# A change to a kernel

A Trainium2 kernel in raw Bass. Each change is traced through the code before it is run; then its result is given, and at the end why.

## The inputs

From the reference program:

~~~python
D_MODEL = 1024
BATCH = 1
SEQ = 1024
DEPTH = 1
GRID_W = 64
CTX_LEN = 256
EPS = 1e-6
RET_HEADS = 4
RET_QK_DIM = 128
RET_V_DIM = 256
RET_QK_WIDTH = RET_HEADS * RET_QK_DIM
RET_V_WIDTH = RET_HEADS * RET_V_DIM
RET_CHUNK = 128
ROPE_BASE = 10000.0
HY_WIDTH = 512
HY_SHORT = 3
HY_POS_DIM = 33
HY_BANDS = (HY_POS_DIM - 1) // 2
HY_FFN = 64
HY_DECAY_TARGET = 1e-2
HY_FAST_PCT = 0.3
HY_SLOW_PCT = 1.5
N_GROUPS = 4
EXPERTS_PER_GROUP = 8
N_EXPERTS = N_GROUPS * EXPERTS_PER_GROUP
TOP_K = 2
EXPERT_HIDDEN = 512
MOE_BLOCK = 128
IN_WIDTH = 2 * RET_QK_WIDTH + 2 * RET_V_WIDTH + 3 * HY_WIDTH + 2 * D_MODEL
IN_SPLITS = (RET_QK_WIDTH, 2 * RET_QK_WIDTH, 2 * RET_QK_WIDTH + RET_V_WIDTH, 2 * RET_QK_WIDTH + 2 * RET_V_WIDTH, 2 * RET_QK_WIDTH + 2 * RET_V_WIDTH + 3 * HY_WIDTH, 2 * RET_QK_WIDTH + 2 * RET_V_WIDTH + 3 * HY_WIDTH + D_MODEL)
MLA_HEADS = 8
QK_NOPE = 64
QK_ROPE = 32
V_DIM = 64
Q_LORA = 384
KV_LORA = 256
Q_BLOCK = 128
MLA_OUT = MLA_HEADS * V_DIM
def setup_inputs(seed=0):
    out = dict(first_inputs(seed))
    for name, value in second_inputs(seed + 1).items():
        if name != "x":
            out[name + "_2"] = value
    return out
def setup_inputs(seed=0):
    import zlib
    import numpy as np
    out = dict(_drawn_inputs(seed))
    spreads = {}
    factors = {'hy_conv_b': 4.084,
     'hy_ffn_b1': 6.079,
     'hy_ffn_freq': 5.954,
     'hy_ffn_b2': 4.314,
     'router_group_b': 4.868,
     'router_expert_b': 4.748,
     'q_norm_g_2': 8.0,
     'kv_norm_g_2': 4.656,
     'k_k_2': 39.064,
     'k_a_2': 3.049,
     'lnx_g_2': 20.345,
     'lnx_b_2': 44.181,
     'gate_b_2': 6.03,
     'router_group_b_2': 12.191,
     'router_expert_b_2': 16.449,
     'norm_final_g_2': 7.869,
     'norm_ffn_g_2': 5.235}
    for name, (base, spread) in spreads.items():
        noise = np.random.default_rng([zlib.crc32(name.encode()), seed]).standard_normal(out[name].shape)
        drawn = base * np.exp(spread * noise) if base else spread * noise
        out[name] = jnp.asarray(drawn.astype(out[name].dtype))
    for name, factor in factors.items():
        out[name] = (out[name] * factor).astype(out[name].dtype)
    return out
~~~

## The kernel

This version passes the check below. Parts that the changes do not touch are left out, as marked.

~~~python
import concourse.bass as bass
from concourse import mybir
from contextlib import ExitStack
import numpy as np
F32 = mybir.dt.float32
I32 = mybir.dt.int32
U32 = mybir.dt.uint32
ALU = mybir.AluOpType
ACT = mybir.ActivationFunctionType
AXX = mybir.AxisListType.X
P = 128
D = 1024
KT = D // P
SEQ = 1024
CTX = 256
HALF = 512
# ... lines 17 to 19 left out
class Mem:
# ... lines 21 to 28 left out
    def sb(self, name, shape, dt=F32):
        return self.stack.enter_context(self.nc.sbuf_tensor(f"{self.phase}_{name}", shape, dt, side=self.side))
    def banks(self, count):
        return [self.stack.enter_context(self.nc.psum_tensor(f"{self.phase}_bank{n}", [P, HALF], F32))
                for n in range(count)]
    def sems(self, *names):
        new = [self.nc.alloc_semaphore(name=f"{self.phase}_{n}") for n in names]
        self.own.extend(new)
        return new
# ... lines 38 to 53 left out
def vec_places():
    places, group, row = {}, 0, 0
    for v in VECS:
        if v is None:
# ... lines 58 to 62 left out
PLACES, VGROUPS = vec_places()
def vec(cols, name, n=0):
    return cols[:, PLACES[name][0] + n:PLACES[name][0] + n + 1]
# ... lines 66 to 70 left out
def copy_aside(m, b, pairs, needed=0):
    asided, = m.sems("asided")
    @b.gpsimd
    def _(gp):
        for n, (dst, src) in enumerate(pairs):
            gp.dma_start(dst, src, allow_slow_non_contiguous=True).then_inc(asided, 16)
            if n >= needed - 1:
                gp.wait_ge(asided, 16 * (n + 1))
    return asided
class Chain:
    def __init__(self, eng, sem, i=None, per=0):
        self.eng, self.sem, self.i, self.per, self.n = eng, sem, i, per, 0
    def __call__(self, ins):
        self.n += 1
        ins.then_inc(self.sem, 1)
        self.eng.wait_ge(self.sem, self.n if self.i is None else self.i * self.per + self.n)
# ... lines 87 to 96 left out
def phase_values_gates(nc, w, xT, dsts, bb, wt, wfull, come, slab):
    M1, M2, M4, M7, M6, M5, M3 = range(1, 8)
    FOLDS, LAST_READ = 9, (1, 2, 6, 3, 8, 4, 9)
    W, GROUPS, ROUNDS = 256, 4, 2
    with Mem(nc, "vgproj") as m:
# ... lines 102 to 104 left out
        mm, made, sums, folded, shifted = m.sems("mm", "made", "sums", "folded", "shifted")
# ... lines 106 to 108 left out
        order = [(r, g, q) for r in range(ROUNDS) for g in range(GROUPS) for q in range(2)]
# ... lines 110 to 125 left out
        def _(pe):
            for n, (r, g, q) in enumerate(order):
# ... lines 128 to 151 left out
        def _(dve):
# ... lines 153 to 179 left out
            for n, (r, g, q) in enumerate(order):
# ... lines 181 to 185 left out
                fold = lambda x: FOLDS * n + x
                u0, u3, u2, u4 = u[:, 0, :], u[:, 1, :], out(1, 1), out(0, 1)
                bias, more = bb[:, c0:c0 + W], bb[:, c0 + W:c0 + 2 * W]
                dve.wait_ge(mm, at(M1))
                dve.tensor_tensor(u0, bank(0), bias, ALU.add).then_inc(folded, 1)
                dve.wait_ge(folded, fold(1))
# ... lines 192 to 195 left out
                dve.wait_ge(folded, fold(3))
                dve.tensor_tensor(u3, bank(5), u2, ALU.add).then_inc(folded, 1)
                dve.wait_ge(folded, fold(4))
                dve.tensor_tensor(u3, u3, more, ALU.add).then_inc(folded, 1)
                dve.wait_ge(folded, fold(5))
# ... lines 201 to 203 left out
                dve.wait_ge(folded, fold(7))
# ... lines 205 to 211 left out
RH = 4
RV = 256
KSCALE = 128 ** -0.5
def phase_context(nc, I, K, R, w_in, X, slab, asked):
    with Mem(nc, "context") as m:
# ... lines 217 to 225 left out
        bias = m.sb("bias", [P, 1536])
# ... lines 227 to 231 left out
        rooted, squared, inv, yok, turned, evac0, evac1 = m.sems("rooted", "squared", "inv", "yok", "turned", "evac0", "evac1")
# ... lines 233 to 235 left out
        scale, shift = lambda k: K.mod[:, 1, 0, k:k + 1], lambda k: K.mod[:, 1, 1, k:k + 1]
# ... lines 237 to 241 left out
        def _(sp):
# ... lines 243 to 249 left out
            sp.dma_start(bias[:, :], I["b_in"][:, 512:2048].to_broadcast([P, 1536])).then_inc(biased, 16)
# ... lines 251 to 254 left out
        def _(pe):
            for t in range(2):
                pe.wait_ge(yok, t + 1)
                for h in range(2):
                    for q in range(4):
                        last = pe.transpose(pair(t, h)[:, q * P:(q + 1) * P], ys[:, t, (4 * h + q) * P:(4 * h + q + 1) * P], K.ident[:, :])
                    last.then_inc(turned, 1)
# ... lines 262 to 280 left out
        def _(act):
# ... lines 282 to 284 left out
            for t in range(2):
                act.wait_ge(squared, t + 1)
                act.activation(ss[:, t, 1:2], ss[:, t, 0:1], ACT.Sqrt, scale=1.0 / D, bias=K.eps[:, 0:1]).then_inc(rooted, 1)
            for t in range(2):
                act.wait_ge(turned, 2 * t + 1)
                for k in range(4):
                    last = act.activation(hcT[:, k, tok(t)], pair(t, 0)[:, tok(k)], ACT.Identity, scale=scale(k), bias=shift(k))
# ... lines 292 to 295 left out
            act.activation(l1[:, :], e[:, :], ACT.Ln, bias=1.0).then_inc(ex, 1)
            act.wait_ge(lg, 1)
            for d in range(2):
                for h in range(RH):
                    last = act.activation(R.DC[:, d, h, :], cpos[:, d * 4:d * 4 + 4], ACT.Exp, scale=R.lg[:, d * RH + h:d * RH + h + 1])
            last.then_inc(ex, 1)
            for h in range(RH):
                for d in range(2):
                    if h:
                        act.wait_ge(chain, 2 + 3 * h)
                    act.activation(tmp[:, d, :], pos[:, 2 + d, :], ACT.Exp, scale=R.lg[:, d * RH + h:d * RH + h + 1]).then_inc(tt, 1)
                for d in range(2):
                    act.activation(R.DQ[:, h, d, :], pos[:, d, :], ACT.Exp, scale=R.lg[:, d * RH + h:d * RH + h + 1])
            for h in range(0, RH, 2):
# ... lines 310 to 312 left out
        def _(dve):
# ... lines 314 to 319 left out
            for t in range(2):
                dve.wait_ge(turned, 2 * t + 2)
# ... lines 322 to 330 left out
            for g in range(3):
                for t in range(2):
                    dve.wait_ge(done, g * 2 + t + 1)
                    dve.tensor_tensor(kv[:, t, g * HALF:(g + 1) * HALF], bk[g * 2 + t][:, :], bias[:, g * HALF:(g + 1) * HALF],
                                      ALU.add).then_inc(ev, 1)
                if g == 0:
                    dve.wait_ge(ex, 3)
                    dve.wait_ge(ev, 2)
                    for d in range(2):
                        for t in range(2):
                            for h in range(RH):
                                dve.tensor_scalar(kd[:, d, t, tok(h)], kv[:, t, tok(h)],
                                                  R.DC[:, d, h, 1 + t:2 + t], KSCALE, ALU.mult, ALU.mult).then_inc(kds, 1)
                if g == 1:
                    for h in range(RH):
                        for d in range(2):
                            dve.wait_ge(tt, 2 * h + d + 1)
                            then(dve.tensor_tensor(tmp[:, d, :], tmp[:, d, :], pos[:, 4 + d, :], ALU.mult))
                        then(dve.tensor_tensor(R.DT[:, h, :], tmp[:, 0, :], tmp[:, 1, :], ALU.add))
            for h in range(0, RH, 2):
                dve.wait_ge(done, stored(1, h))
                dve.tensor_copy(R.S0[:, 1, h:h + 2, :].rearrange("p h n -> p (h n)"), bk[2 + h // 2][:, :])
def phase_qk(nc, K, w, xT, qk, bcol, wt, ws, cs, come, wfull, slab, asked, aside):
# ... lines 354 to 360 stand in the diff
        b = m.block()
        order = [2 * p + n for p in range(NPAIRS) for n in (1, 0)]
        stored = lambda tile: 7 * (tile // 2) + (6 if tile % 2 else 7)
        @b.sync
        def _(sp):
            for p in range(2, NPAIRS):
                pairs.request(sp, w, p)
            for to, what, sem in asked:
                sp.dma_start(to, what).then_inc(sem, 16)
        @b.gpsimd
        def _(gp):
            gp.memset(sc[:, 0:1], 1.0).then_inc(scale_ok, 1)
            gp.memset(sc[:, 1:2], KSCALE).then_inc(scale_ok, 1)
            gp.dma_start(*aside, allow_slow_non_contiguous=True).then_inc(asided, 16)
            for p in range(NPAIRS):
                pairs.weight_sums(gp, p)
            gp.wait_ge(asided, 16)
        @b.tensor
        def _(pe):
            for p in range(NPAIRS):
                pairs.products(pe, p)
        @b.scalar
        def _(act):
# ... lines 384 to 412 stand in the diff
        qd = m.sb("qd", [P, 2, 2, SEQ])
        kn = m.sb("kn", [P, 2, NCH, P])
        on = m.sb("on", [P, NCH, RV])
        sc = m.sb("sc", [P, NCH, P])
        sq = m.sb("sq", [P, 2, RV])
        ss = m.sb("ss", [P, 3, NCH])
        bk = m.banks(8)
        (gated, qdone, kturn, kscaled, scored, masked, upd, stated, outd, ssum, rstd, normed, turned, stored, inv) = m.sems(
            "gated", "qdone", "kturn", "kscaled", "scored", "masked", "upd", "stated", "outd", "ssum", "rstd", "normed", "turned", "stored", "inv")
        b = m.block()
        chunk = lambda c: slice(c * P, (c + 1) * P)
        place = lambda n: slice(n * RV, (n + 1) * RV)
        value = lambda h, c: v[:, c, place(h)]
        update = lambda d, n: bk[4 * d + n // 2][:, place(n % 2)]
        chunk_of = lambda d, n: n if d == 0 else NCH - 1 - n
        state_at = {1: 0, 0: NCH}
        @b.tensor
        def _(pe):
            def scores(h):
                for c in (4, 5, 6, 7, 0, 1, 2, 3):
                    pe.transpose(bk[6 + c // 4][:, chunk(c % 4)], qk[:, 4 + h, chunk(c)], K.ident[:, :]).then_inc(kturn, 1)
                for c in range(NCH):
                    pe.matmul(bk[4 + c // 4][:, chunk(c % 4)], qk[:, 4 + h, chunk(c)], qk[:, h, chunk(c)], start=True, stop=True).then_inc(scored, 1)
            scores(0)
            for h in range(RH):
# ... lines 438 to 447 left out
                for c in range(NCH):
                    o = bk[c // 2][:, place(c % 2)]
                    pe.wait_ge(stated, 16 * h + 8 + min(c // 2 * 2 + 3, 8))
                    pe.matmul(o, sc[:, c, :], value(h, c), start=True, stop=False)
                    pe.matmul(o, qd[:, h % 2, 0, chunk(c)], st[:, 0, c, :], start=False, stop=False)
                    pe.matmul(o, qd[:, h % 2, 1, chunk(c)], st[:, 1, c, :], start=False, stop=True).then_inc(outd, 1)
                if h + 1 < RH:
                    scores(h + 1)
                for c in range(NCH):
                    pe.wait_ge(normed, NCH * h + c // 2 * 2 + 2)
                    for x in range(2):
                        pe.transpose(bk[c // 2][:, chunk(c % 2 * 2 + x)], on[:, c, chunk(x)], K.ident[:, :]).then_inc(turned, 1)
        @b.vector
        def _(dve):
            def queries(h):
                for d in range(2):
                    dve.tensor_tensor(qd[:, h % 2, d, :].rearrange("p (c n) -> p c n", n=P), qk[:, h, :].rearrange("p (c n) -> p c n", n=P),
                                      R.DQ[:, h:h + 1, d, :].to_broadcast([P, NCH, P]), ALU.mult).then_inc(qdone, 1)
            def masks(h):
                for x in range(2):
                    dve.wait_ge(scored, NCH * h + 4 * x + 4)
                    dve.tensor_tensor(sc[:, 4 * x:4 * x + 4, :], bk[4 + x][:, :].rearrange("p (c n) -> p c n", n=P),
# ... lines 470 to 472 left out
            for h in range(RH):
# ... lines 474 to 481 left out
                if h + 1 < RH:
# ... lines 483 to 487 left out
                if h:
                    dve.wait_ge(turned, 16 * h)
# ... lines 490 to 492 left out
                if h + 1 < RH:
                    masks(h + 1)
        @b.scalar
        def _(act):
# ... lines 497 to 504 left out
            for h in range(RH):
# ... lines 506 to 511 left out
                act.activation(ss[:, 1, :], ss[:, 0, :], ACT.Sqrt, scale=1.0 / RV, bias=K.eps[:, 0:1]).then_inc(rstd, 1)
                if h + 1 < RH:
                    keys(h + 1)
                for n in range(4):
                    act.wait_ge(turned, 16 * h + 4 * n + 4)
                    for x in range(2):
                        last = act.activation(qk[:, h + 4 * x, place(n)].rearrange("p (c n) -> p c n", c=2),
# ... lines 519 to 530 left out
def phase_front(nc, I, K, fl, rn, ring, F, src):
    NT = SEQ // P
    RING = len(ring)
    with Mem(nc, "front") as m:
# ... lines 535 to 557 left out
        loaded, zeroed, turned, cols_ok, silu_ok, ada_mm, ada_out, ada_cols = m.sems(
            "loaded", "zeroed", "turned", "cols_ok", "silu_ok", "ada_mm", "ada_out", "ada_cols")
# ... lines 560 to 595 left out
        def _(pe):
# ... lines 597 to 635 left out
            for g in range(VGROUPS):
                pe.transpose(cb[:, g * P:(g + 1) * P], rows[:, g, :], K.ident[:, :]).then_inc(turned, 1)
# ... lines 638 to 663 left out
        def _(act):
# ... lines 665 to 696 left out
            for j, name in enumerate(("c", "c_ctx")):
                r = PLACES[name][0]
                act.activation(cc[:, :, j], K.cols[:, r:r + 8], ACT.Silu).then_inc(silu_ok, 1)
# ... lines 700 to 719 left out
        def _(dve):
# ... lines 721 to 727 left out
            for n in range(2):
# ... lines 729 to 741 left out
                if n == 0:
                    dve.wait_ge(turned, VGROUPS)
                    dve.tensor_copy(K.cols[:, :], cb[:, 0:VGROUPS * P]).then_inc(cols_ok, 1)
# ... lines 745 to 763 left out
            cols = cb[:, VGROUPS * P:VGROUPS * P + 96].rearrange("p (n j) -> p n j", j=2)
            for n in (0, 24):
                last = dve.tensor_tensor(ada[:, n:n + 16, :], cols[:, n:n + 16, :],
                                         K.cols[:, at + n:at + n + 16].rearrange("p (n a) -> p n a", a=1).to_broadcast([P, 16, 2]), ALU.add)
            then(last)
            for out, vecname, sc, sh, j in ((0, "norm1_g", 1, 0, 0), (1, "norm1_g", 1, 0, 1), (2, "norm2_g", 4, 3, 0)):
                g = PLACES[vecname][0]
                dve.scalar_tensor_tensor(K.mod[:, out, 0, :], ada[:, sc * 8:sc * 8 + 8, j], 1.0,
                                         K.cols[:, g:g + 8], ALU.add, ALU.mult)
# ... lines 773 to 777 left out
def phase_forward_norm(nc, I, K, fl, F, he, ho, H, src, outT, aside, scale, shift):
    NT, XS, YS, SPARE = SEQ // P, 3, 3, 3
    with Mem(nc, "fwdnorm") as m:
        tab, x, full, xin = F.tab, F.x, F.full, F.xin
        odd = m.sb("odd", [P, 2, C])
        half = aside[:, 0:2, :].rearrange("p a (b n) -> p a b n", b=2)
        neg = aside[:, 2, :].rearrange("p (k a n) -> p k a n", k=2, a=4)
# ... lines 785 to 791 left out
        summed, rooted, inv, yok, turned = m.sems("summed", "rooted", "inv", "yok", "turned")
        b = m.block()
        tok = lambda t: slice(t * P, (t + 1) * P)
        GROUPS = ((((COS[0], 0, 0),), ((COS[1], 0, 2),)),
# ... lines 796 to 813 left out
        def _(pe):
            for j in range(8):
# ... lines 816 to 822 left out
                for h in range(2):
# ... lines 824 to 826 left out
                    for n, (a, of, r) in enumerate(terms):
# ... lines 828 to 836 left out
                    last.then_inc(turned, 1)
        @b.scalar
        def _(act):
            def squares(t):
# ... lines 841 to 845 left out
                act.activation(ss[:, t, 1:2], ss[:, t, 0:1], ACT.Sqrt, scale=1.0 / D, bias=K.eps[:, 0:1]).then_inc(rooted, 1)
# ... lines 847 to 849 left out
            for j in range(NT):
                act.wait_ge(turned, 2 * j + 1)
                for k in range(4):
                    last = act.activation(outT[:, k, tok(j)], nb[0][:, k * P:(k + 1) * P], ACT.Identity, scale=scale(k), bias=shift(k))
# ... lines 854 to 862 left out
        def _(dve):
# ... lines 864 to 866 left out
            def normed(t):
# ... lines 868 to 870 left out
                if t >= YS:
                    dve.wait_ge(turned, 2 * (t - YS) + 2)
# ... lines 873 to 880 left out
            for j in range(NT):
                if j + 2 < NT:
                    normed(j + 2)
                dve.wait_ge(turned, 2 * j + 2)
# ... lines 885 to 906 left out
def phase_convolve(nc, I, K, zn, H, prod, xc, hyT):
    SPLIT = 3 * P
    with Mem(nc, "conv") as m:
# ... lines 910 to 979 left out
        def _(act):
            for n in range(8):
# ... lines 982 to 985 left out
                if n == 3:
                    for c in range(4):
                        act.activation(diag[:, c, :], K.ident[:, :], ACT.Copy, scale=vec(K.cols, "hy_skip", c)).then_inc(diags, 1)
# ... lines 989 to 1031 left out
def phase_merge(nc, name, parts, K, mixedT, gate_w, gate_col, slab, ahead, came, late, crossed=False):
# ... lines 1033 to 1035 left out
    with Mem(nc, name) as m:
# ... lines 1037 to 1042 left out
        mm, asided, made, added, sums, copied, folded, ready, sig, prod, summed, lated = m.sems(
# ... lines 1044 to 1054 left out
        def request(sp, s, cols):
            for j in turn:
                k0, n, src, off = srcs[j]
                sp.dma_start(w[:, s, k0:k0 + n, :], src[:, :, cols(off)]).then_inc(full[s][j], 16)
                for c in (0, 64) if crossed and j == 2 else ():
                    sp.dma_start(w[c:c + 64, s, nk:nk + ka, :], wa[64 - c:128 - c, :, cols(0)]).then_inc(full[s][2], 16)
# ... lines 1061 to 1073 left out
        def _(gp):
            for to, what in ahead:
                gp.dma_start(to, what, allow_slow_non_contiguous=True).then_inc(asided, 16)
# ... lines 1077 to 1089 left out
        def _(pe):
            with pe.Fori(0, 4) as i:
                for s in range(2):
                    for n, (j, h) in enumerate(((2, 0), (3, 0), (3, 1), (2, 1))):
# ... lines 1094 to 1097 left out
                        if j == 3 and h == 0 and ahead:
                            pe.wait_ge(asided, 16 * len(ahead))
# ... lines 1100 to 1138 left out
        def _(act):
            act.sem_inc(sig, 4)
            with act.Fori(0, 4) as i:
                for s in range(2):
# ... lines 1143 to 1145 left out
                    for n, (g, h) in enumerate(((1, 1), (0, 0), (1, 0), (0, 1))):
                        hold(act, ready, i * 8 + (4 * s + n + 1))
                        act.activation(sg[:, g, h, :], sg[:, g, h, :], ACT.Sigmoid,
                                       bias=K.cols[:, bass.ds(i * 2 + (s + gate_col + 8 * g), 1)]).then_inc(sig, 1)
# ... lines 1150 to 1196 left out
def phase_mix_route(nc, name, I, K, X, w, wt, xT, mix_gate, scale, shift, rgw, rgb, rew, reb, T, y_dram, w1, w3, w2):
# ... lines 1198 to 1202 left out
    with Mem(nc, name) as m:
# ... lines 1204 to 1228 left out
        gt = m.sb("gt", [P, 2, HALF]) if mix_gate is not None else None
# ... lines 1230 to 1232 left out
        summed, rooted, inv, yok, turned, evac0, evac1 = m.sems("summed", "rooted", "inv", "yok", "turned", "evac0", "evac1")
# ... lines 1234 to 1239 left out
        def _(sp):
            def up_weights(n):
                for j, wj in enumerate((w1, w3)):
# ... lines 1243 to 1271 left out
        def _(pe):
# ... lines 1273 to 1289 left out
            def turn(t):
                pe.wait_ge(yok, t + 1)
                for h in range(2):
# ... lines 1293 to 1296 left out
                    last.then_inc(turned, 1)
# ... lines 1298 to 1319 left out
        def _(act):
            for i in range(1, NT + 2):
                if i - 1 < NT:
# ... lines 1323 to 1328 left out
                    act.activation(ss[:, t, 1:2], ss[:, t, 0:1], ACT.Sqrt, scale=1.0 / D, bias=K.eps[:, 0:1]).then_inc(rooted, 1)
                if i >= 2:
                    u = i - 2
                    act.wait_ge(turned, 2 * u + 1)
                    if u >= 2:
                        act.wait_ge(logit, u - 1)
                    for k in range(4):
                        last = act.activation(uT[:, u % 2, k, :], tb[0][:, k * P:(k + 1) * P], ACT.Identity, scale=scale(k),
                                              bias=shift(k) if shift else 0.0)
# ... lines 1338 to 1343 left out
        def _(dve):
            for i in range(NT + 2):
                if 0 <= i - 1 < NT:
# ... lines 1347 to 1351 left out
                    if t >= SLOTS:
                        dve.wait_ge(turned, 2 * (t - SLOTS) + 2)
                        dve.wait_ge(ysaved[t % SLOTS], 16 * (t // SLOTS))
                    dve.tensor_scalar(ys[:, t % SLOTS, :], X[:, t, :], ss[:, t, 2:3], None, ALU.mult).then_inc(yok, 1)
                if i >= 2:
                    u = i - 2
                    dve.wait_ge(turned, 2 * u + 2)
# ... lines 1359 to 1364 left out
                if i < NT:
                    for h in range(2):
                        n = 2 * i + h
                        dve.wait_ge(mixed, mixed_at(i, h))
                        if mix_gate is None:
# ... lines 1370 to 1462 left out
def phase_experts(nc, name, K, hidden, w1, w3, w2, scale, shift, T, y_dram, out_dram, gate=None, ahead=()):
    HT = hidden // P
    with Mem(nc, name) as m:
# ... lines 1466 to 1471 left out
        gt = m.sb("gt", [P, WIDE]) if gate is not None else None
# ... lines 1473 to 1479 left out
        pairs = dict(min_val=1, max_val=MAXB // 2)
        @b.sync
        def _(sp):
            def load(s, e, free):
                sp.wait_ge(wufree, free)
                for j, wj in enumerate((w1, w3)):
# ... lines 1486 to 1551 left out
        def _(act):
            n = act.value_load(T.nb[0:1, 0:1], **pairs)
            def scaled(slot):
                for k in range(KT):
                    last = act.activation(uT[:, slot, k, :], bk[k // 4][:, k % 4 * BT:(k % 4 + 1) * BT], ACT.Identity, scale=scale(k),
                                          bias=shift(k) if shift else 0.0)
# ... lines 1558 to 1561 left out
            with act.Fori(0, n) as i:
                for s in range(2):
# ... lines 1564 to 1568 left out
                    for j in range(2):
                        if gate is not None:
# ... lines 1571 to 1582 left out
        def _(dve):
# ... lines 1584 to 1588 left out
            if gate is not None:
# ... lines 1590 to 1593 left out
            with dve.Fori(0, n) as i:
                for s in range(2):
# ... lines 1596 to 1599 left out
                    if gate is not None:
# ... lines 1601 to 1606 left out
def phase_combine(nc, name, K, X, T, out_dram, gain, out):
    NT = SEQ // P
    G = 4
    with Mem(nc, name) as m:
# ... lines 1611 to 1633 left out
        def _(act):
            for t in range(NT):
# ... lines 1636 to 1640 left out
                act.activation(ss[:, 1, t:t + 1], ss[:, 0, t:t + 1], ACT.Sqrt, scale=1.0 / D, bias=K.eps[:, 0:1]).then_inc(rooted, 1)
# ... lines 1642 to 1664 left out
class Pairs:
    M1, M2, M5, M6, M7, M4, M3 = range(1, 8)
    def __init__(self, m, hT, slab, bk, order=range(8), w=None, ws=None, full=None):
        self.order = order
        self.bk, (self.b11, self.b12), (self.b21, self.b22) = bk, *quarters(hT)
        self.t1, self.t2, self.t3, self.t4 = [slab[:, 2 * n:2 * n + 2, :].rearrange("p a (b n) -> p (a b) n", b=2) for n in range(4)]
        self.w = m.sb("w", [P, 2, KT, 2, P]) if w is None else w
        self.ws = m.sb("ws", [P, 3, 4, P]) if ws is None else ws
        self.u = m.sb("u", [P, 3, HALF])
        self.full = m.sems("full0", "full1") if full is None else full
        self.mm, self.made, self.added, self.sums, self.copied, self.folded = m.sems("mm", "made", "added", "sums", "copied", "folded")
    def request(self, sp, w, p):
        if p >= 2:
            sp.wait_ge(self.mm, 7 * (p - 1))
        sp.dma_start(self.w[:, p % 2, :, :, :].rearrange("p k n c -> p k (n c)"), w[:, :, 2 * self.order[p] * P:2 * (self.order[p] + 1) * P]).then_inc(self.full[p % 2], 16)
# ... lines 1680 to 1713 left out
        pe.wait_ge(self.made, 1)
        if p:
            pe.wait_ge(self.folded, 7 * p - 2)
        quarter(5, summed(0), self.t1)
        pe.wait_ge(self.sums, p + 1)
        pe.wait_ge(self.made, 2)
        quarter(3, summed(1), self.t2)
        pe.wait_ge(self.made, 3)
        quarter(4, raw(0, 1), self.t3)
        pe.wait_ge(self.made, 4)
        if p:
            pe.wait_ge(self.folded, 7 * p - 1)
        quarter(2, raw(1, 1), self.t4)
        if p:
            pe.wait_ge(self.folded, 7 * p)
        quarter(6, summed(2), self.b22)
    def copy(self, act, p):
        if p:
# ... lines 1732 to 1738 stand in the diff
                ins = dve.tensor_tensor(o, bk[bank][:, :], x, ALU.add)
            else:
                ins = dve.scalar_tensor_tensor(o, bk[bank][:, :], bias(2 * self.order[p] + n), x, ALU.add, ALU.add)
            ins.then_inc(self.folded, 1)
        dve.wait_ge(self.copied, p + 1)
        dve.wait_ge(self.mm, 7 * p + self.M2)
        add(1, u[:, 0, :], out(0, 0), 0)
        dve.wait_ge(self.mm, 7 * p + self.M6)
        add(3, u[:, 0, :], u[:, 1, :])
        dve.wait_ge(self.folded, 7 * p + 2)
        dve.wait_ge(self.mm, 7 * p + self.M7)
        add(4, u[:, 1, :], u[:, 2, :])
        dve.wait_ge(self.folded, 7 * p + 3)
        add(5, u[:, 2, :], out(1, 1), 1)
# ... lines 1753 to 1758 stand in the diff
        dve.wait_ge(self.folded, 7 * p + 7)
def phase_taps(nc, K, name, w, xT, slab, zc, zn, tap, bias, aside):
    ORDER = (2, 4, 3, 5, 0, 1)
    npairs = len(ORDER)
    with Mem(nc, name) as m:
        up = m.sb("up", [P, 2, SEQ + 2])
        bk = m.banks(8)
        pairs = Pairs(m, xT, slab, bk, ORDER)
        zero, chain, asided, gated, tr, tapped, moved = m.sems("zero", "chain", "asided", "gated", "tr", "tapped", "moved")
        b = m.block()
        each = -(-len(aside) // npairs)
        end = npairs - 1
        @b.sync
        def _(sp):
            for p in range(npairs):
                pairs.request(sp, w, p)
        @b.gpsimd
        def _(gp):
# ... lines 1777 to 1795 left out
        def _(act):
            for p in range(npairs):
                pairs.copy(act, p)
                for to, what in aside[p * each:(p + 1) * each]:
                    act.dma_start(to, what).then_inc(asided, 16)
            for n in (1, 0):
                t = 2 * ORDER[end] + n
                act.wait_ge(pairs.folded, 7 * end + (6 if n else 7))
                act.activation(zc[:, t, :], up[:, n, 0:SEQ], ACT.Identity, scale=tap(0, t), bias=tap(3, t)).then_inc(tapped, 1)
# ... lines 1805 to 1807 left out
            act.wait_ge(asided, 16 * len(aside))
        @b.vector
        def _(dve):
# ... lines 1811 to 1813 left out
            for p in range(npairs):
                pairs.fold(dve, p, lambda n, h: up[:, n, 1 + h * HALF:1 + (h + 1) * HALF], bias)
                for x, n in enumerate((1, 0) if p == end else (0, 1)):
# ... lines 1817 to 1827 left out
def phase_rwkv_inputs(nc, I, K, W, w, xT, slab, Z, kinv):
    NT, NPAIRS, LAST = SEQ // P, 7, 14
    with Mem(nc, "ri") as m:
# ... lines 1831 to 1834 left out
        pairs = Pairs(m, xT, slab, bk)
# ... lines 1836 to 1843 left out
        odd = pairs.w[:, NPAIRS % 2, :, 0, :]
        @b.sync
        def _(sp):
            for p in range(NPAIRS):
# ... lines 1848 to 1851 left out
            sp.wait_ge(pairs.mm, 7 * (NPAIRS - 1))
            sp.dma_start(odd, w[:, :, LAST * P:(LAST + 1) * P]).then_inc(pairs.full[NPAIRS % 2], 16)
        @b.gpsimd
        def _(gp):
# ... lines 1856 to 1858 left out
            for p in range(NPAIRS):
                pairs.weight_sums(gp, p)
        @b.tensor
        def _(pe):
            two = W.headones[:, :].rearrange("p (h n) -> p h n", h=2)[:, :, 0]
            for p in range(NPAIRS):
# ... lines 1865 to 1874 left out
            pe.wait_ge(pairs.full[NPAIRS % 2], 16 * (NPAIRS // 2) + 16)
            pe.wait_ge(pairs.copied, NPAIRS)
            pe.wait_ge(pairs.folded, 7 * NPAIRS - 6)
# ... lines 1878 to 1882 left out
        def _(act):
            for p in range(NPAIRS):
                pairs.copy(act, p)
                for q in range(max(p - 3, 0), max(p - 2, 0)):
                    act.wait_ge(conv, 4 + q + 1)
                    for h in range(2):
                        if q:
                            act.wait_ge(normed, 2 * q + h - 1)
                        act.activation(sq[:, h, :], Z[:, 4 + q, h * HALF:(h + 1) * HALF], ACT.Square, scale=vec(K.cols, "k_k_2", q)).then_inc(squared, 1)
# ... lines 1892 to 1901 left out
        def _(dve):
            then = Chain(dve, chain)
            def shift(t, n):
                o = Z[:, t, :]
                then(dve.tensor_scalar(o, up[:, n, 0:SEQ], K.cols[:, mu_p + t:mu_p + t + 1], None, ALU.mult))
                then(dve.scalar_tensor_tensor(o, up[:, n, 1:SEQ + 1], W.mid[:, t:t + 1], o, ALU.mult, ALU.add))
                dve.scalar_tensor_tensor(o, up[:, n, 2:SEQ + 2], K.cols[:, mu_n + t:mu_n + t + 1], o, ALU.mult, ALU.add).then_inc(conv, 1)
            pairs.token_sums(dve)
            dve.tensor_tensor(W.mid[:, :], K.cols[:, mu_p:mu_p + 15], K.cols[:, mu_n:mu_n + 15], ALU.add).then_inc(mixed, 1)
# ... lines 1911 to 1914 left out
            dve.tensor_scalar(W.ka1[:, :], K.cols[:, k:k + 4], -1.0, 1.0, ALU.mult, ALU.add)
            dve.tensor_scalar(W.half_w[:, 0, :], K.cols[:, w0:w0 + 8], 0.5, None, ALU.mult)
            dve.tensor_scalar(W.half_w[:, 1, :], K.cols[:, a0:a0 + 8], 0.5, None, ALU.mult)
# ... lines 1918 to 1921 left out
            for p in range(NPAIRS):
                pairs.fold(dve, p, lambda n, h: up[:, n, 1 + h * HALF:1 + (h + 1) * HALF])
                for n in range(2):
                    shift(2 * p + n, n)
                if p == 2:
                    dve.wait_ge(came, 16 * len(tables))
                    for q in range(NP):
                        dve.tensor_scalar(W.headrk[:, q, :], W.headones[:, :], K.cols[:, rk + q:rk + q + 1], None, ALU.mult)
# ... lines 1930 to 1935 left out
J = 4
# ... lines 1937 to 1942 left out
def count(order, i, name):
    return i * len(order) + (len(order) + order.index(name) + 1)
def before(order, i, name):
    return i * len(order) + (order.index(name) + 1)
# ... lines 1947 to 1950 left out
MADE = ("kd0", "kd1", "kk0", "kk1", "b0", "b1", "bs0", "bs1")
SPREAD = (0, 2, 1, 3)
def block(g, d):
    it = g % STEPS
# ... lines 1955 to 1957 left out
def made(g, name):
    order = MADE + (("sum0", "sum1") if again(g) else ())
    return sum(len(MADE) + 2 * again(x) for x in range(g)) + order.index(name) + 1
# ... lines 1961 to 1964 left out
def phase_rwkv_chunks(nc, K, W, Z, kinv, Y, bv, hole):
    with Mem(nc, "rc") as m:
# ... lines 1967 to 2005 left out
        logits, tanhed, gatesok, scanned, shifted, decayed, fallen, making, ready, rowed, turned, alone = m.sems(
            "logits", "tanhed", "gatesok", "scanned", "shifted", "decayed", "fallen", "making", "ready", "rowed", "turned", "alone")
# ... lines 2008 to 2021 left out
        order = lambda d: tuple(range(J)) if d == 0 else tuple(range(J - 1, -1, -1))
# ... lines 2023 to 2028 left out
        def _(gp):
# ... lines 2030 to 2042 left out
            def make(g):
# ... lines 2044 to 2047 left out
                for d in range(2):
                    gp.tensor_scalar(bd[:, d, 1, :], sa[:, 1, d, :], vec(K.cols, "k_a_2", p), W.ka1[:, p:p + 1], ALU.mult, ALU.add).then_inc(making, 1)
# ... lines 2050 to 2103 left out
        def _(pe):
            def mm(out, lhsT, rhs, cross=0, start=True, stop=True):
                for n, hp in enumerate(heads):
# ... lines 2107 to 2109 left out
            def gate_logits(g, to=side):
                p = g // STEPS
                for j, (up, src) in enumerate(((W.wup, 12), (W.aup, 13))):
# ... lines 2113 to 2117 left out
            def spread_norms(p):
                for t in range(8):
                    for h, hp in enumerate(heads):
# ... lines 2121 to 2156 left out
            for s in range(TURNS):
# ... lines 2158 to 2209 left out
                def turn_a():
                    pe.wait_ge(tanhed, 4 * min(s + 3, TURNS))
                    for d in range(2):
                        for j in SPREAD:
                            last = mm(bk[d][:, 2, j * CH:(j + 1) * CH], at_j(now[:, d, 0, :], j), eye)
                        last.then_inc(turned, 1)
# ... lines 2216 to 2297 left out
        def _(act):
            def gate(g, d):
# ... lines 2300 to 2304 left out
                for x in range(2):
                    act.activation(sa[:, x, d, :], (side[d] if g else bk[d][:, 0, :])[:, x * SB:(x + 1) * SB], ACT.Tanh, scale=0.5,
                                   bias=W.half_w[:, x, 4 * d + p:4 * d + p + 1]).then_inc(tanhed, 1)
            def gate_half(g, x):
                act.wait_ge(tanhed, 4 * g + 4)
                act.activation(sa[:, x, :, :], sa[:, x, :, :], ACT.Identity, scale=0.5, bias=W.half[:, 0:1]).then_inc(gatesok, 1)
# ... lines 2311 to 2321 left out
            def out_rows(q, x):
                act.wait_ge(omm, 2 * q + x + 1)
                act.activation(Z[:, 8 + q, hs[x]], side[x][:, :], ACT.Identity, scale=vec(K.cols, "lnx_g_2", q), bias=vec(K.cols, "lnx_b_2", q)).then_inc(ot, 1)
# ... lines 2325 to 2335 left out
            for s in range(TURNS):
# ... lines 2337 to 2367 left out
                for l in range(2, 6):
# ... lines 2369 to 2376 left out
                    if l == 4:
                        for d in range(2):
                            act.wait_ge(turned, 2 * s + d + 1)
# ... lines 2380 to 2401 left out
                if it == 0 and p:
                    act.wait_ge(ochain, shaped(p - 1, "sq1"))
                    act.activation(st[:, 3, :, :], st[:, 2, :, :], ACT.Sqrt, scale=1.0 / CH, bias=W.lnx_eps[:, 0:1]).then_inc(orstd, 1)
        @b.vector
        def _(dve):
# ... lines 2407 to 2412 left out
            def keys(p, x):
                dve.wait_ge(spread, 2 * p + x + 1)
                dve.scalar_tensor_tensor(kk[:, p % 2, hs[x]], Z[:, 4 + p, hs[x]], vec(K.cols, "k_k_2", p), side[x][:, :], ALU.mult, ALU.mult).then_inc(kked, 1)
# ... lines 2416 to 2534 left out
def phase_rwkv_out(nc, K, W, Z, p, Y, bv, ahead):
    with Mem(nc, f"ro{p}") as m:
# ... lines 2537 to 2566 left out
        def _(act):
            act.wait_ge(chain, 6)
            act.activation(st[:, 3, :, :], st[:, 2, :, :], ACT.Sqrt, scale=1.0 / CH, bias=W.lnx_eps[:, 0:1]).then_inc(rooted, 1)
# ... lines 2570 to 2584 left out
def phase_entry(nc, I, K, T, rows, gr, x_dram, hT, hT_dram, w, wcame, cT, ring, ahead):
    NT, G, X = SEQ // P, len(ring), K.X
    parts = ((0, QL, 0, 3, "q_norm_g_2"), (QL, KVL, 3, 2, "kv_norm_g_2"))
    with Mem(nc, "entry") as m:
# ... lines 2589 to 2597 left out
        added, squared, rooted, chain, normed, again, yok, turned, projected, zrooted, znok, zturned, cout, saved, kept = m.sems(
# ... lines 2599 to 2624 left out
        def _(pe):
            def turn(t):
                pe.wait_ge(yok, t + 1)
                for h in range(2):
# ... lines 2629 to 2632 left out
                    last.then_inc(turned, 1)
# ... lines 2634 to 2660 left out
        def _(act):
            then = Chain(act, squared)
            def mean_root(src, out, n, root, sem):
                then(act.activation(sq[:, 0:n], src, ACT.Square, accum_out=out))
                act.activation(root, out, ACT.Sqrt, scale=1.0 / n, bias=K.eps[:, 0:1]).then_inc(sem, 1)
            for i in steps:
                if 0 <= i + 1 < NT:
                    u = i + 1
                    act.wait_ge(turned, 2 * u + 1)
# ... lines 2670 to 2694 left out
        def _(dve):
            then = Chain(dve, chain)
            for i in steps:
                if 0 <= i + 1 < NT:
                    u = i + 1
                    dve.wait_ge(turned, 2 * u + 2)
# ... lines 2701 to 2724 left out
                if 0 <= i + 2 < NT:
# ... lines 2726 to 2728 left out
                    if u >= 2:
                        dve.wait_ge(turned, 2 * (u - 2) + 2)
# ... lines 2731 to 2741 left out
def phase_mla_values(nc, name, wr, wv, fold, wcome, vcome, hT, cT, rope, KTs, V):
    with Mem(nc, name) as m:
        t = m.sb("t", [P, SEQ])
        bk = m.banks(8)
        mm, turned, folded, vmm, ev = m.sems("mm", "turned", "folded", "vmm", "ev")
        b = m.block()
        @b.tensor
        def _(pe):
# ... lines 2750 to 2754 left out
            for h in range(2):
                pe.wait_ge(turned, h + 1)
# ... lines 2757 to 2768 left out
        def _(dve):
            for h in range(2):
                hh = slice(h * HALF, (h + 1) * HALF)
                dve.wait_ge(mm, h + 1)
                dve.tensor_tensor(t[64:128, hh], bk[h][64:128, :], rope[64:128, 0, hh], ALU.mult).then_inc(turned, 1)
# ... lines 2774 to 2783 left out
def phase_mla_heads(nc, name, K, w_uq, w_ukv, cT, rope, KTs, V, oT):
    NQ = SEQ // P
    with Mem(nc, name) as m:
# ... lines 2787 to 2790 left out
        sc = [m.stack.enter_context(nc.psum_tensor(f"{name}_sc{n}", [P, SEQ], F32)) for n in range(2)]
# ... lines 2792 to 2797 left out
        LAST = MH * NQ
# ... lines 2799 to 2882 left out
        def _(act):
# ... lines 2884 to 2889 left out
            def exps(g):
# ... lines 2891 to 2893 left out
                act.activation(pb[:, g % 2, :], sc[g % 2][:, :], ACT.Exp, bias=mx[:, g % 2:g % 2 + 1], accum_out=sm[:, g % 2:g % 2 + 1]).then_inc(exped, 1)
# ... lines 2895 to 2914 left out
        def _(dve):
# ... lines 2916 to 2918 left out
            def maxima(g):
# ... lines 2920 to 2922 left out
                dve.tensor_reduce(mx[:, g % 2:g % 2 + 1], sc[g % 2][:, :], AXX, ALU.max, negate=True).then_inc(mxed, 1)
# ... lines 2924 to 2948 left out
def mla(nc, I, K, S, T, ahead, w_in, hT, oT):
    rr = lambda n: I[n].rearrange("l (k p) n -> p (l k) n", p=P)
    with Mem(nc, "mla") as m:
# ... lines 2952 to 2958 left out
        fold = rest[:, 1536:1600]
# ... lines 2960 to 2981 left out
def retention_branch(nc, I, K, S, w_in, hT, qk, spare):
    with Mem(nc, "ret") as m:
# ... lines 2984 to 2991 left out
        cs, ws = K.X[:, 2:4, :], K.X[:, 0:2, :].rearrange("p a n -> p (a n)")[:, 0:12 * P].rearrange("p (x k n) -> p x k n", x=3, k=4)
# ... lines 2993 to 3031 left out
def moe(nc, tag, I, K, S, T, w_out, mixedT, wu, spare, mix_gate, hidden, scale, shift, run_cols, names, gate=None, ahead=None):
# ... lines 3033 to 3036 left out
        T.be = mx.sb("be", [1, MAXB], I32)
# ... lines 3038 to 3046 left out
def first(nc, I, K, S, T, ahead):
    w_in = rows_to_tiles(I["w_in"])
    with Mem(nc, "mix") as mm:
# ... lines 3050 to 3052 left out
        qk = mm.sb("qk", [P, 8, SEQ])
# ... lines 3054 to 3116 left out
def two_blocks(nc, I, out):
    Mem.spent = []
    with Mem(nc, "all") as m:
        K = Named()
        K.ident = m.sb("ident", [P, P])
        K.ones = m.sb("ones", [P, P])
        K.eps = m.sb("eps", [P, 1])
        K.cols = m.sb("cols", [P, VGROUPS * P])
# ... lines 3125 to 3129 left out
        S.normed = nc.dram_tensor("keep_normed", [SEQ, D], F32, kind="Internal").ap()
        S.rows = nc.dram_tensor("keep_rows", [MAXB * BT, D], F32, kind="Internal").ap()
        K.modrun, K.ffnrun = m.sb("modrun", [P, 2, KT]), m.sb("ffnrun", [P, KT])
        K.mod, K.gt, K.X = m.sb("mod", [P, 3, 2, 8]), m.sb("gt", [P, 2, D]), m.sb("X", [P, KT, D])
# ... lines 3134 to 3159 left out
def hyena_constants():
# ... lines 3161 to 3174 left out
    order = [cos[0], cos[2], cos[1], cos[3], sin[0], sin[2], sin[1], sin[3], -cos[3], -sin[3]]
# ... lines 3176 to 3230 left out
def mla_constants():
# ... lines 3232 to 3237 left out
    fold = np.zeros((128, 64))
# ... lines 3239 to 3255 left out
    arrays, I = {}, {}
# ... lines 3257 to 3259 left out
        I[name] = nc.dram_tensor(f"in_{name}", a.shape, mybir.dt.from_np(a.dtype), kind="ExternalInput").ap()
# ... lines 3261 to 3264 left out
~~~

## The check

Each version is built for the chip and then run in the instruction-level simulator with its race detector on. The run must end, and the outputs must be finite and agree with the reference within bounds. A version can fail by a data race, a semaphore race, a deadlock, NaN or inf, wrong values, a read of memory that it has not written, or a refusal by the build. The simulator fills memory that was never written with NaN and refuses most reads of bytes that still belong to an earlier tile. The race detector takes semaphore waits and drains, with what follows from them, as order. Queue order serves between TensorE's matmuls and transposes, except in the row-tile case below; on another engine it does not order a compute instruction's write after an earlier compute instruction's read, whatever the distance. It also counts as data races, when nothing orders them, two engines on one PSUM bank and 32-partition quadrant, reads included; two matmuls from different row tiles of one tiling mode into one bank and quadrant; and two Pool instructions in which different Q7 cores both read or both write the same 16 partitions, the cores being counted from each operand's start partition. A wait on an engine's compute instruction covers its earlier compute instructions. Most reads of SBUF or PSUM bytes last written under another tensor's name are refused, padding included.

## Change 1, to the kernel above

~~~diff
--- before.py
+++ after.py
@@ -354,7 +354,7 @@
     NPAIRS, TILES = RH, 2 * RH
     with Mem(nc, "qk") as m:
         sc = m.sb("sc", [P, 2])
-        t = m.sb("t", [P, 2, SEQ])
+        t = aside[1].rearrange("p (x a) n -> p x a n", x=2)
         bk = m.banks(8)
         pairs = Pairs(m, xT, slab, bk, range(NPAIRS), wt, ws, wfull)
         asided, scale_ok, swapped, turned, roped = m.sems("asided", "scale_ok", "swapped", "turned", "roped")
@@ -384,29 +384,37 @@
             for x, tile in enumerate(order):
                 if x % 2 == 0:
                     pairs.copy(act, x // 2)
+                if x == 0:
+                    act.wait_ge(asided, 16)
                 act.wait_ge(pairs.folded, stored(tile))
-                if x:
-                    act.wait_ge(roped, x)
+                if x >= 2:
+                    act.wait_ge(roped, x - 1)
                 for q in range(4):
                     here, there = 32 * q, 32 * (q ^ 1)
-                    act.dma_start(t[here:here + 32, 1, :], qk[there:there + 32, tile, :]).then_inc(swapped, 16)
+                    act.dma_start(t[here:here + 32, x % 2, 1, :], qk[there:there + 32, tile, :]).then_inc(swapped, 16)
         @b.vector
         def _(dve):
             pairs.token_sums(dve)
             dve.wait_ge(come, 16)
             dve.wait_ge(scale_ok, 2)
-            for x, tile in enumerate(order):
-                if x % 2 == 0:
-                    p = x // 2
-                    pairs.fold(dve, p, lambda n, h: qk[:, 2 * p + n, h * HALF:(h + 1) * HALF], lambda n: K.cols[:, bcol + n:bcol + n + 1])
-                scale = sc[:, tile // RH:tile // RH + 1]
-                if x:
-                    dve.wait_ge(roped, x)
-                dve.scalar_tensor_tensor(t[:, 0, :], qk[:, tile, :], scale, cs[:, 0, :], ALU.mult, ALU.mult).then_inc(turned, 1)
+            dve.wait_ge(asided, 16)
+            def cosines(x):
+                tile = order[x]
+                if x >= 2:
+                    dve.wait_ge(roped, x - 1)
+                dve.scalar_tensor_tensor(t[:, x % 2, 0, :], qk[:, tile, :], sc[:, tile // RH:tile // RH + 1], cs[:, 0, :], ALU.mult, ALU.mult).then_inc(turned, 1)
+            def sines(x):
+                tile = order[x]
                 dve.wait_ge(swapped, 64 * (x + 1))
-                dve.scalar_tensor_tensor(t[:, 1, :], t[:, 1, :], scale, cs[:, 1, :], ALU.mult, ALU.mult).then_inc(turned, 1)
+                dve.scalar_tensor_tensor(t[:, x % 2, 1, :], t[:, x % 2, 1, :], sc[:, tile // RH:tile // RH + 1], cs[:, 1, :], ALU.mult, ALU.mult).then_inc(turned, 1)
                 dve.wait_ge(turned, 2 * x + 2)
-                dve.tensor_tensor(qk[:, tile, :], t[:, 0, :], t[:, 1, :], ALU.add).then_inc(roped, 1)
+                dve.tensor_tensor(qk[:, tile, :], t[:, x % 2, 0, :], t[:, x % 2, 1, :], ALU.add).then_inc(roped, 1)
+            for p in range(NPAIRS):
+                pairs.fold(dve, p, lambda n, h: qk[:, 2 * p + n, h * HALF:(h + 1) * HALF], lambda n: K.cols[:, bcol + n:bcol + n + 1],
+                           lambda: cosines(2 * p))
+                sines(2 * p)
+                cosines(2 * p + 1)
+                sines(2 * p + 1)
 def phase_retention(nc, I, K, R, qk, v, g, st):
     NCH = SEQ // P
     with Mem(nc, "ret") as m:
@@ -1732,7 +1740,7 @@
             act.wait_ge(self.folded, 7 * p - 5)
         act.wait_ge(self.mm, 7 * p + self.M1)
         act.activation(self.u[:, 0, :], self.bk[0][:, :], ACT.Identity).then_inc(self.copied, 1)
-    def fold(self, dve, p, out, bias=None):
+    def fold(self, dve, p, out, bias=None, ahead_of_last=None):
         bk, u = self.bk, self.u
         def add(bank, x, o, n=None):
             if bias is None or n is None:
@@ -1753,6 +1761,9 @@
         add(5, u[:, 1, :], u[:, 1, :])
         dve.wait_ge(self.mm, 7 * p + self.M4)
         add(2, u[:, 2, :], out(1, 0), 1)
+        if ahead_of_last is not None:
+            dve.wait_ge(self.folded, 7 * p + 6)
+            ahead_of_last()
         dve.wait_ge(self.folded, 7 * p + 5)
         dve.wait_ge(self.mm, 7 * p + self.M3)
         add(6, u[:, 1, :], out(0, 1), 0)
~~~

### Trace

1. The diff, hunk by hunk.
 - `phase_qk`, allocation: `t` changes from its own `[P, 2, SEQ]` tensor to a view `[P, 2, 2, SEQ]` of `aside[1]`, the source of the Pool DMA `gp.dma_start(*aside, ...)`.
 - `phase_qk`, scalar: a new `asided` wait at x = 0; the `roped` wait goes from `x` to `x - 1` and starts at x = 2; the four swap DMAs write `t[..., x % 2, 1, :]` and still add to `swapped`.
 - `phase_qk`, vector: a new `asided` wait. The loop becomes `cosines(x)` and `sines(x)`, with slot `x % 2`; `cosines(2 * p)` runs inside the fold.
 - `Pairs.fold`: a new argument `ahead_of_last`, called after `wait_ge(self.folded, 7 * p + 6)` and before the add of bank 6.

2. The new storage. Does anything write `aside[1]` while the copy still reads it? The copy is `gp.dma_start(*aside, ...).then_inc(asided, 16)`. The writers through `t` are ScalarE-issued DMAs and VectorE instructions. ScalarE has `act.wait_ge(asided, 16)` at x = 0 before its first DMA, and VectorE has `dve.wait_ge(asided, 16)` before `cosines(0)`. One DMA adds 16 in all, so the value is complete and means that the read has ended. Whether `aside[1]` is an SBUF tensor of shape [P, 4, SEQ], and whether anyone needs its old bytes later, lies in the caller's left-out lines. As a save-aside, its contents are meant to be free once copied. The slots are written before being read: `t[:, s, 0, :]` by `cosines`, `t[:, s, 1, :]` by the four DMAs, which cover partitions 0..127 in blocks of 32.

3. The fold hook. `order` is 1, 0, 3, 2, and so on. For p = 0, `cosines(0)` reads tile 1 in full. Its halves are `out(1, 1)`, written by `add(5, u[:, 2, :], out(1, 1), 1)`, and `out(1, 0)`, written by `add(2, u[:, 2, :], out(1, 0), 1)`. The latter is the sixth increment, and `stored(1)` = 6 agrees. The hook waits for `7 * p + 6` first, so both halves are in place. The remaining add writes `out(0, 1)`, which is tile 0, not touched by the hook. `cosines(1)` reads tile 0 after the fold's closing wait for `7 * p + 7`. No gap there.

4. Could the hook deadlock? Inside it `cosines(2p)` waits on `roped` at `2p - 1` for p >= 1. At p = 1 that is 1, and `roped` reaches 2 from instructions issued before this fold. It waits on nothing from TensorE or ScalarE. ScalarE at x = 2 does `pairs.copy(act, 1)`, which waits `folded` 2 and `mm`, before any wait that needs fold 1. VectorE's `asided` wait depends only on a Pool DMA issued after two memsets. No cycle appears.

5. Slot reuse by VectorE and the `turned` counts. `turned`: cosines(0) 1, sines(0) 2, cosines(1) 3, sines(1) 4; the order per x is unchanged, so `wait_ge(turned, 2 * x + 2)` gives 2, 4, ..., 16. Slot 0 is rewritten at x = 2: `cosines(2)` waits `roped` 1, posted by the add of x = 0 that read slot 0. ScalarE's DMAs for x = 2 wait `roped` 1 too. At x = 7 both wait 6, the add of x = 5, the last user of slot 1. Double buffering is right for the rewrites.

6. `swapped`. All swap DMAs, of both slots, add to this one semaphore: 4 x 16 = 64 per x. VectorE waits `dve.wait_ge(swapped, 64 * (x + 1))`. Can DMAs of x + 1 be in flight when it waits for x? Before the change, x = 1 was held by `act.wait_ge(roped, 1)`, and `roped` 1 follows the wait `swapped >= 64`; so only one tile's four DMAs were ever in flight.
 Now x = 0: ScalarE waits `asided` 16 and `folded` 6, then issues four DMAs reading tile 1. x = 1: `if x >= 2` skips the `roped` wait, and only `folded` >= 7 is waited. `folded` 7 comes from the fold's last add on VectorE, which lies after `cosines(0)` but before `sines(0)`. Nothing between `folded` 6 and `folded` 7 waits on `swapped`. So ScalarE issues four further DMAs, reading tile 0 into slot 1, while those of x = 0 may be unfinished.

7. What can satisfy the wait? Up to 128 increments are outstanding when `sines(0)` waits for 64. Any mix reaching 64 releases it, for example three DMAs of x = 0 plus one of x = 1. The eight DMAs leave one ScalarE queue; does that order them? The Trainium skill's DMA page says completion is not FIFO per issuing engine and that two DMAs in flight sharing one semaphore let the later one's early engine completions fill the count. It asks for one semaphore per in-flight slot. So the queue does not close this.

8. Does a later wait help? x = 2: `stored(3)` = 13 needs fold 1, which VectorE issues after `sines(1)` has waited `swapped` 128. So between pairs all is drained, and at x = 2 the count starts complete at 128. Then x = 3 needs `folded` 14 and `roped` 2, both reached before `sines(2)` waits for 192; its four DMAs overlap those of x = 2. At the end, x = 6 and x = 7: `folded` 27 and 28, `roped` 5 and 6, while `sines(6)` waits for 448. The ambiguity occurs at every even x, and each odd x waits for the full total.

9. Consequence in memory. After a mixed 64, `sines(0)` may read part of `t[:, 0, 1, :]` before its DMA lands, and the following `tensor_tensor` writes `qk[:, 1, :]` while a swap DMA may still read it. Those data hazards follow from the same ambiguous wait. The root is the wait itself, which increments of two unordered groups of DMAs can meet.

10. Remaining places. `roped` waits on both engines count one-by-one VectorE increments, unambiguous. `asided` has one producer. `Pairs.fold` used by other phases passes no hook, so its default None leaves those phases unchanged. The operands of `cosines` and `sines` keep partition start 0 and F32.

11. Weighing. The aliasing of `aside[1]` depends partly on left-out lines but is guarded by the `asided` waits. The certain fault is `swapped`: the relaxation of the `roped` wait lets x and x + 1 in flight on one semaphore, with intermediate waits on it, from the first pair on. The forecast is a semaphore race at `dve.wait_ge(swapped, 64)`, with data races on `t` and `qk` behind it.

Verdict before the run: it fails with a semaphore race (chance of passing: 5 in 100).

### Result

The version failed with a semaphore race.

~~~text
SemaphoreRace: DVE (I-2491) waits for semaphore $100 qk_swapped >= 64, which can be met by Activation (I-2406) (incremented it to 16), Activation (I-2407) (incremented it to 32), Activation (I-2408) (incremented it to 48), Activation (I-2409) (incremented it to 64) and also by Activation (I-2408) (incremented it to 48), Activation (I-2409) (incremented it to 64), Activation (I-2411) (incremented it to 80), Activation (I-2412) (incremented it to 96): on hardware the wait may pass after either.
~~~

## Trying a fix

Steps 6 and 7 found it: I-2491 is the `swapped` wait in `sines(0)`; I-2406 to I-2409 are the four DMAs of x = 0, I-2411 and I-2412 belong to x = 1. Each slot of `t` needs its own semaphore and count.

~~~diff
--- before.py
+++ after.py
@@ -358,5 +358,5 @@
         bk = m.banks(8)
         pairs = Pairs(m, xT, slab, bk, range(NPAIRS), wt, ws, wfull)
-        asided, scale_ok, swapped, turned, roped = m.sems("asided", "scale_ok", "swapped", "turned", "roped")
+        asided, scale_ok, *swapped, turned, roped = m.sems("asided", "scale_ok", "swapped0", "swapped1", "turned", "roped")
         b = m.block()
         order = [2 * p + n for p in range(NPAIRS) for n in (1, 0)]
@@ -392,5 +392,5 @@
                 for q in range(4):
                     here, there = 32 * q, 32 * (q ^ 1)
-                    act.dma_start(t[here:here + 32, x % 2, 1, :], qk[there:there + 32, tile, :]).then_inc(swapped, 16)
+                    act.dma_start(t[here:here + 32, x % 2, 1, :], qk[there:there + 32, tile, :]).then_inc(swapped[x % 2], 16)
         @b.vector
         def _(dve):
@@ -406,5 +406,5 @@
             def sines(x):
                 tile = order[x]
-                dve.wait_ge(swapped, 64 * (x + 1))
+                dve.wait_ge(swapped[x % 2], 64 * (x // 2 + 1))
                 dve.scalar_tensor_tensor(t[:, x % 2, 1, :], t[:, x % 2, 1, :], sc[:, tile // RH:tile // RH + 1], cs[:, 1, :], ALU.mult, ALU.mult).then_inc(turned, 1)
                 dve.wait_ge(turned, 2 * x + 2)
~~~

Each slot now counts 64, 128, 192, 256. DMAs of x + 2 wait for `roped` at x + 1, posted after `sines(x)` has waited, so no uncounted increment can meet that wait. The same wait finishes the reads of `qk` before the add overwrites it. One more semaphore is allocated, a small risk. What remains is whether left-out callers use the bytes of `aside[1]` meanwhile; that weighs little. Chance of passing: 90 in 100.

The patched version passed the check.

The pass confirms the forecast: two semaphores with counts of their own remove the ambiguous wait, and `aside[1]` as storage raised no fault in the simulator; the patched version was not run on a chip. The patch cures the fault and adds no order between the two tiles' swap DMAs. It gives up only one more semaphore, and both tiles' swap DMAs may still be in flight together. The run does not test the fold hook or the aliasing alone.

## Why change 1 failed

The Trainium skill's DMA page gives the rule: DMAs finish independently, so one semaphore serves one in-flight slot. Where a wait counts DMA increments, an increment that it does not count is safe only when ordered after the wait or after the counted increments. Before the change, `if x: act.wait_ge(roped, x)` put the next tile's DMAs after the wait. That page reports stale reads on trn2 from such sharing, so a chip could read stale bytes here too (not run).

The trace in hindsight. The forecast was right, by the real cause. Step 6 decided it, and step 7 added the rule for a shared count. Recounted: `stored` gives 6, 7, 13, 14, 20, 21, 27, 28 along `order`; the ambiguous `swapped` waits were 64, 192, 320 and 448, at x = 0, 2, 4 and 6; `turned` ends at 16. Step 9's data hazards on `t` and `qk` follow from the ambiguous wait, and the patched version passes without them. Step 2 left the shape and later use of `aside[1]` to left-out caller lines; the aliasing stays in the patched version, so its pass settles that doubt for the simulator.

To carry over. When a change to double buffering relaxes the wait that kept one group of DMAs in flight, check whether the next group can start before the consumer's intermediate wait on the same semaphore; if so, and nothing orders its increments after the counted ones either, give each slot its own semaphore and count, or restore an order.
